# A change to a kernel

A Trainium2 kernel in Tile. Each change is traced through the code before it is run; then its result is given, and at the end why.

## The inputs

From the reference program:

~~~python
D_MODEL = 1024
BATCH = 1
SEQ = 256
DEPTH = 1
DEC_BATCH = 8
DEC_SEQ = 8
PAST_LEN = 2048
PAGE_SIZE = 128
N_META = 16
C_CONV = D_MODEL
CONF_W = 31
D_INNER = 2 * D_MODEL
M_HEADDIM = 64
M_HEADS = D_INNER // M_HEADDIM
M_GROUPS = 8
HPG = M_HEADS // M_GROUPS
M_STATE = 128
M_CONV_W = 4
CONV_DIM = D_INNER + 2 * M_GROUPS * M_STATE
SSD_CHUNK = 128
N_IN = 2 * C_CONV + D_INNER + CONV_DIM + M_HEADS + 2 * D_MODEL
PEER_HEADS = 8
N_KEYS = 128
N_EXPERTS = N_KEYS * N_KEYS
PEER_TOPK = 16
D_KEY = 256
PEER_BLOCK = 256
EPS = 1e-6
kernel_name = "hybrid_conformer_ssd_peer_step"
~~~

The reference program's inputs, by name, type and shape:

~~~text
x_prompt: float32 [1, 256, 1024]
x_sample: float32 [8, 8, 1024]
cache_conf: float32 [1, 8, 30, 1024]
cache_mconv: float32 [1, 8, 3, 4096]
state_ssm: float32 [1, 8, 32, 64, 128]
meta_tokens: float32 [16, 1024]
norm1_w: float32 [1, 1024]
w_in: float32 [1, 1024, 10272]
b_in: float32 [1, 10272]
conf_dw_w: float32 [1, 31, 1024]
conf_dw_b: float32 [1, 1024]
conf_ln_g: float32 [1, 1024]
conf_ln_b: float32 [1, 1024]
w_conf_out: float32 [1, 1024, 1024]
b_conf_out: float32 [1, 1024]
m_conv_w: float32 [1, 4, 4096]
m_conv_b: float32 [1, 4096]
dt_bias: float32 [1, 32]
A_log: float32 [1, 32]
D_skip: float32 [1, 32]
m_norm_w: float32 [1, 2048]
w_m_out: float32 [1, 2048, 1024]
w_o: float32 [1, 1024, 1024]
norm2_w: float32 [1, 1024]
peer_w_q: float32 [1, 1024, 2048]
peer_keys: float32 [1, 8, 2, 128, 128]
peer_u: float32 [1, 16384, 1024]
peer_v: float32 [1, 16384, 1024]
final_norm_w: float32 [1024]
~~~

## The kernel

This version passes the check below. Parts that the changes do not touch are left out, as marked.

~~~python
from contextlib import ExitStack
import numpy as np
import concourse.bass as bass
import concourse.tile as tile
from concourse import mybir
F32 = mybir.dt.float32
F32R = mybir.dt.float32r
BF = mybir.dt.bfloat16
F16 = mybir.dt.float16
I32 = mybir.dt.int32
U32 = mybir.dt.uint32
AF = mybir.ActivationFunctionType
OP = mybir.AluOpType
AX = mybir.AxisListType
D = 1024
KD = 8
TP = 272
NQ = 8
TS = 8
PJ = 512
T = TP + NQ * TS
# ... lines 22 to 28 left out
TILES = ((256, 80), (0, 128), (128, 128))
OTILES = ((256, 64), (0, 128), (128, 128))
PH = 8
NK = 128
# ... lines 33 to 35 left out
NGAT = 128
NX = 8
XQ = 128 // max(NX, 1)
ND = T2 - NGAT - NX
# ... lines 40 to 42 left out
HG = 4
# ... lines 44 to 48 left out
PW = 2
SB = 84
# ... lines 51 to 53 left out
LM = (0.05, 0.05, 0.1, 0.5, 0.999)
# ... lines 55 to 62 left out
PLACE = (42, 55)
LASTP = 126
XW = 70
# ... lines 66 to 87 left out
NCST = _cst_layout()
NCK = CST["segs"][0]
NCM = CST["tri"][0]
# ... lines 91 to 126 left out
    for t0 in (0, 128):
        m[:, t0:t0 + 128] = np.where(i[:, None] <= i[None, :], 0.0, -1e30)
    return m
def body(tc, ia, oa, stop=None):
    nc = tc.nc
    with ExitStack() as top:
        cp = top.enter_context(tc.tile_pool(name="cp", bufs=1))
        ps = top.enter_context(tc.tile_pool(name="ps", bufs=1, space=bass.MemoryType.PSUM))
# ... lines 135 to 137 left out
        xp = xs.enter_context(tc.tile_pool(name="xp", bufs=1, side=RIGHT))
        order = [None]
        pin = [True]
        def mm(*a_, **kw):
            i_ = nc.tensor.matmul(*a_, **kw)
            if pin[0]:
                tc.keep_in_program_order(i_)
        def tr(*a_):
            i_ = nc.tensor.transpose(*a_)
            if pin[0]:
                tc.keep_in_program_order(i_)
        def chain(i_):
            if order[0] is not None:
                tc.add_manual_dep(i_.ins, order[0], mybir.DependencyInfo(mybir.DependencyClass.NoSync,
                                                                         mybir.DependencyReason.DATA),
                                  reason="table order")
            order[0] = i_.ins.name
        chain(nc.scalar.preload_act_table_set("natural_log_exp_and_others"))
        xT = xp.tile([128, KD, T], F32, name="xT")
# ... lines 157 to 164 left out
        def V(name, j):
            o, n = VEC[name]
            return vec[:, o + j:o + j + 1]
# ... lines 168 to 173 left out
        ident = C("ident")
        ones = C("ones")
        def act(out, in_, f, **kw):
            i_ = nc.scalar.activation(out, in_, f, **kw)
            chain(i_)
            return i_
        def pj(name="pj"):
            return ps.tile([128, PJ], F32, name=name, tag="pj", bufs=3)[:, :T]
# ... lines 182 to 195 left out
        def split(h, l, src, on_pool=False, on_dve=False):
            (nc.vector.tensor_copy if on_dve else nc.scalar.copy)(h, src)
            (nc.gpsimd if on_pool else nc.vector).tensor_tensor(l, src, h.bitcast(F32), op=OP.subtract)
        def stack3(dst, src, n, pool, tag):
            w_ = src.shape[-1]
            r_ = pool.tile([128, T], F32, name="s3r", tag=tag, bufs=2)[:n, :w_]
# ... lines 202 to 210 left out
        def proj(out, w, act, first=True, last=True):
# ... lines 212 to 217 left out
            raw = wp.tile([128, KD, 128], F32, name="wraw", bufs=rb[0])
            nc.sync.dma_start(raw, src[i].rearrange("p (k m) -> p k m", m=128))
            h = wp.tile([128, KD, 128], F32R, name="wh", bufs=2)
# ... lines 221 to 226 left out
        lm, nw = [LM[3]], [NW0]
# ... lines 228 to 230 left out
            return ps.tile(shape, F32, name=name, tag="misc", bufs=2)
        wp = top.enter_context(tc.tile_pool(name="wp", bufs=1))
        mix = top.enter_context(ExitStack())
        mp = mix.enter_context(tc.tile_pool(name="mp", bufs=1))
        tp = mix.enter_context(tc.tile_pool(name="tp", bufs=1))
# ... lines 236 to 239 left out
        dp = dt_scope.enter_context(tc.tile_pool(name="dp", bufs=1))
# ... lines 241 to 244 left out
        cstm.append(mp.tile([128, NCM - NCK], F32, name="cstm"))
        cstm.append(dp.tile([128, NCST - NCM], F32, name="cstd"))
# ... lines 247 to 261 left out
        for i in range(3):
            r_ = wp.tile([128, KD, 128], F32, name="wraw", bufs=rb[0])
            nc.sync.dma_start(r_, ia["w_in"][(4, 5, 6)[i]].rearrange("p (k m) -> p k m", m=128))
            raws.append(r_)
            for n_, l_ in (("wh", whs), ("wl", wls)):
                l_.append(wp.tile([128, KD, 128], F32R, name=n_, bufs=2) if i < 2 else
# ... lines 268 to 292 left out
        on, _ = VEC["n1"]
# ... lines 294 to 302 left out
        keep(act(t, t, AF.Exp, scale=-0.5))
# ... lines 304 to 318 left out
        keep(act(e, e, AF.Exp, scale=-1.0))
# ... lines 320 to 333 left out
        ready = [ps.tile([128, PJ], F32, name="pj", tag="pj", bufs=3) for _ in range(3)]
# ... lines 335 to 355 left out
            pf = ps.tile([128, PJ], F32, name=name, tag="pj", bufs=3)
# ... lines 357 to 362 left out
        def spread_in(c0, n, src, rows=128, copy=nc.scalar.copy):
# ... lines 364 to 368 left out
        def step_sizes():
# ... lines 370 to 387 left out
            for i, (t0, L) in enumerate(TILES):
# ... lines 389 to 392 left out
                if i == 0:
                    sg = C("seg")
                    for q in range(9):
                        mm(p3[:, q], sg[:, q:q + 1].to_broadcast([128, 128]), dk[:, H:], start=True, stop=True)
# ... lines 397 to 401 left out
            act(wt_, p2[:, :, 1], AF.Exp)
            act(el, p3, AF.Exp)
# ... lines 404 to 412 left out
            keep(nc.vector.tensor_copy(identb, ident))
            fixed.extend((acs3, id3, mneg, identb))
            yield
        MCAT = MC + TP + NQ * (MC + TS)
        CCAT = CC + TP + NQ * (CC + TS)
        def samp(ap):
            return ap.rearrange("p (q c) -> p q c", q=NQ)
        def conv_long(cat, j, dst):
# ... lines 421 to 425 left out
            for w in range(CW):
                wv = V("conf_w", j * CW + w)
                to = dst if w == CW - 1 else acc
                for lo, hi, i_ in ((0, SQ, cat[:, w + NM:w + TP]), (SQ, T2, cs[:, :, w:w + TS])):
# ... lines 430 to 432 left out
                    if w == 0:
                        nc.scalar.activation(o, i_, AF.Identity, scale=wv, bias=V("conf_b", j))
                    else:
                        t = nc.vector.scalar_tensor_tensor(o, i_, wv, a_, op0=OP.mult, op1=OP.add)
                        if before is not None:
                            tc.declare_no_dep(t.ins, before.ins, reason="prompt and sample columns are disjoint")
                        before = t
            tc.cur_priority = at
        def conv_short(cat, j, dst, of):
            n = MCAT - MC
            o = of[:, :n]
            for w in range(MW):
                wv = V("m_w", j * MW + w)
                if w == 0:
                    nc.scalar.activation(o, cat[:, :n], AF.Identity, scale=wv, bias=V("m_b", j))
                else:
                    nc.vector.scalar_tensor_tensor(o, cat[:, w:w + n], wv, o, op0=OP.mult, op1=OP.add)
# ... lines 450 to 453 left out
        def ccopy(o, i):
            return (nc.scalar.copy if lm[0] != LM[3] else nc.gpsimd.tensor_copy)(o, i)
        def cat_fill(cat, hist, cache):
            nc.gpsimd.memset(cat[:, :hist], 0.0)
            cs = samp(cat[:, hist + TP:])
            i_ = ccopy(cs[:, :, :hist], samp(cache))
            if fills[0]:
                fills[0] -= 1
                keep(i_)
# ... lines 463 to 469 left out
        def xbc(g):
            tiles = [pair(F32, "xg"), None]
            def step(c_, j):
# ... lines 473 to 478 left out
                nc.scalar.activation(cpr[:, NM:], p[:, :SQ], AF.Identity, bias=V("b_in", 8 * g + c_))
                nc.scalar.activation(cpr[:, :NM], p[:, T2:], AF.Identity, bias=V("b_in", 8 * g + c_))
                nc.scalar.activation(csm, samp(p[:, SQ:T2]), AF.Identity, bias=V("b_in", 8 * g + c_))
                cat_save(cat, MC, mnew[:, j, :])
                conv_short(cat, j, tiles[c_ // 2][:, c_ % 2, :], pf[:, :MCAT])
            return tiles, [lambda c_=c_, j=j: step(c_, j) for c_, j in enumerate((2 * g, 2 * g + 1, 16 + g, 24 + g))]
        def zproj(g):
            sz = tp.tile([128, 2, T2], F32, name="sz", bufs=2)
            def step(b):
                p = project(8 * g + 6 + b, xo)[:, :T2]
                act(sz[:, b, :], p, AF.Silu, bias=V("b_in", 8 * g + 6 + b))
            return sz, [lambda b=b: step(b) for b in range(2)]
        def conf(j):
            pa = []
            def value():
                pa.append(project(8 * j + 4)[:, :T])
            def gated():
                pb = project(8 * j + 5)[:, :T]
                sg = tp.tile([128, T], F32, name="xnf", bufs=2)
                act(sg, pb, AF.Sigmoid, bias=V("b_in", 8 * j + 5))
# ... lines 499 to 502 left out
                ba, first = V("b_in", 8 * j + 4), (bool if j else keep)
                first(nc.vector.scalar_tensor_tensor(cpr[:, NM:], pa[0][:, :SQ], ba, sg[:, :SQ], op0=OP.add, op1=OP.mult))
                first(nc.vector.scalar_tensor_tensor(cpr[:, :NM], pa[0][:, T2:], ba, sg[:, T2:], op0=OP.add, op1=OP.mult))
                first(nc.vector.scalar_tensor_tensor(csm, samp(pa[0][:, SQ:T2]), ba, samp(sg[:, SQ:T2]), op0=OP.add, op1=OP.mult))
# ... lines 507 to 510 left out
                if 0 < j < G - 1:
                    nc.gpsimd.tensor_tensor(csum, csum, cb[:, j, :T2], op=OP.add)
# ... lines 513 to 518 left out
        def ssd(g, xg, bc, sz):
            BT, CT = bc[:, 0, :], bc[:, 1, :]
            st = sp.tile([128, NQ, 256], F32, name="st", bufs=2)
            nc.sync.dma_start(st, ia["state"][g])
# ... lines 523 to 526 left out
            def decay(r):
                h = 4 * g + r
                pb = ps.tile([128, T], F32, name="pdec", tag="y", bufs=2)[:, :T2]
                mm(pb, id3[:, h:h + 1].to_broadcast([3 * H, 128]), acs3[:, :T2], start=True, stop=False)
                mm(pb, identb, mneg[:, :T2], start=False, stop=True)
                for i, (t0, L) in enumerate(OTILES):
                    act(dec[:, r, t0:t0 + L], pb[:, t0:t0 + L], AF.Exp, bias=acs[i][:, h:h + 1])
            def growth(b):
                pb = ps.tile([128, T], F32, name="pdec", tag="y", bufs=2)[:, :T2]
                for r in range(2):
                    h = 4 * g + 2 * b + r
                    mm(pb[r * 64:(r + 1) * 64], id3[:, h:h + 1].to_broadcast([3 * H, 64]), acs3[:, :T2],
                       start=True, stop=True)
                act(e2[:, b], pb, AF.Exp)
            def decay_b(q):
                return el[:, q, 4 * g:4 * g + 4, None].to_broadcast([128, 4, P])
            def turn(i):
                p = misc([128, 384], "ptr")
                for c_, src in enumerate((xg[:, 0], xg[:, 1], BT)):
                    tr(p[:, c_ * 128:(c_ + 1) * 128], chunk(src, i, c_), ident)
                x_ = sp.tile([128, 384], F32, name=f"xt{i}")
                nc.scalar.copy(x_[:, 256:], p[:, 256:])
                nc.vector.tensor_tensor(r4(x_[:, :256]), r4(p[:, :256]),
                                        dtok[i][:, 4 * g:4 * g + 4, None].to_broadcast([128, 4, P]), op=OP.mult)
                w_ = sp.tile([128, 4, P], F32, name=f"wx{i}")
                nc.gpsimd.tensor_tensor(w_, r4(x_[:, :256]),
                                        wd[i][:, 4 * g:4 * g + 4, None].to_broadcast([128, 4, P]), op=OP.mult)
                xt.append(x_)
                wx.append(w_.rearrange("p r c -> p (r c)"))
            def inner(i):
                t0, L = OTILES[i]
                p = misc([128, 128], "pcb")
                mm(p[:, :L], chunk(BT, i, 2), CT[:, t0:t0 + L], start=True, stop=True)
                dv = dec[:, :, t0:t0 + L]
                nc.vector.tensor_tensor(dv, dv, p[:, None, :L].to_broadcast([128, 4, L]), op=OP.mult)
            def state(i):
# ... lines 563 to 567 left out
                else:
                    nc.gpsimd.tensor_tensor(r4(h_), r4(hs[-1]), decay_b(8 + i), op=OP.mult)
                    nc.vector.tensor_tensor(h_, h_, p, op=OP.add)
                hs.append(h_)
            def running():
                pq = misc([128, 256], "pq")
                for s_ in range(2):
                    for j in range(4):
                        mm(pq[32 * j:32 * j + 32], cz[:, 4 * s_ + j, :], st[:, 4 * s_ + j, :],
                           start=(s_ == 0), stop=(s_ == 1))
                nc.scalar.copy(oq, pq)
                for q in range(NQ):
                    nc.gpsimd.tensor_tensor(r4(st[:, q]), r4(st[:, q]), decay_b(q), op=OP.mult)
            def out(b):
                py = ps.tile([128, T], F32, name="py", tag="y", bufs=2)[:, :T2]
                po = ps.tile([128, T], F32, name="po", tag="y", bufs=2)[:, :T2]
                bs = slice(b * 128, b * 128 + 128)
                for i, (t0, L) in enumerate(OTILES):
                    for r in (2 * b, 2 * b + 1):
                        s = slice((r % 2) * 64, (r % 2) * 64 + 64)
                        mm(py[s, t0:t0 + L], xt[i][:, r * P:(r + 1) * P], dec[:, r, t0:t0 + L],
                                         start=True, stop=True)
                mm(po[:, SQ:], oq[:, bs], C("selq")[:, :S0], start=True, stop=True)
                for i in (1, 2):
                    t0, L = TILES[i]
                    mm(po[:, t0:t0 + L], hs[i - 1][:, bs], CT[:, t0:t0 + L], start=True, stop=True)
                y = xg[:, b, :T2]
                nc.vector.scalar_tensor_tensor(y, y, V("dskip", 2 * g + b), py, op0=OP.mult, op1=OP.add)
                yo = tp.tile([128, T], F32, name="yo", bufs=2)[:, :T2]
                nc.vector.tensor_tensor(yo, po, e2[:, b], op=OP.mult)
                nc.gpsimd.tensor_tensor(y, y, yo, op=OP.add)
                nc.gpsimd.tensor_tensor(y, y, sz[:, b, :], op=OP.mult)
            def update():
                four = [f() for _ in range(2) for f in (
                    lambda: misc([128, 512], "pst2"), lambda: ps.tile([128, PJ], F32, name="pst2", tag="pj", bufs=3))]
                for r in range(2):
                    for s_ in range(4):
                        t_ = slice(32 * s_, 32 * s_ + 32)
                        mm(four[s_][:, r * 256:(r + 1) * 256], Bm[t_, r], wx[0][t_], start=True, stop=True)
                for s_ in (1, 3, 0, 2):
                    sv = st[:, 2 * s_:2 * s_ + 2].rearrange("p q c -> p (q c)")
                    nc.vector.tensor_tensor(sv, sv, four[s_], op=OP.add)
# ... lines 610 to 622 left out
            for s_ in range(2):
                nc.scalar.copy(cz[:, 4 * s_:4 * s_ + 4, 8 * s_:8 * s_ + 8],
                               CT[:, SQ + 32 * s_:SQ + 32 * s_ + 32].rearrange("p (q t) -> p q t", q=4))
# ... lines 626 to 629 left out
            for r in (2, 0, 1):
                nc.scalar.activation(Bm[:, r], xt[0][:, 256:], AF.Copy, scale=C("segs")[:, r:r + 1])
# ... lines 632 to 647 left out
            nc.gpsimd.tensor_tensor(sq[0], sq[0], sq[1], op=OP.add)
            update()
            nc.sync.dma_start(oa["ssm_s"][g], st)
# ... lines 651 to 655 left out
            else:
                nc.vector.tensor_tensor(pgn, pgn, p[:G], op=OP.add)
            ygf.append(xg)
# ... lines 659 to 665 left out
        def gnorm(g, r24):
            p = ps.tile([128, T], F32, name="pgb", tag="y", bufs=2)[:, :T2]
            mm(p, id3[:, g:g + 1].to_broadcast([3 * H, 128]), r24, start=True, stop=True)
            for b in range(2):
                y = ygf[g][:, b, :T2]
                nc.vector.scalar_tensor_tensor(y, y, V("m_norm", 2 * g + b), p, op0=OP.mult, op1=OP.mult)
        def gsplit(g):
# ... lines 673 to 676 left out
            yg.append((yh, yl))
        def gate_tile(n):
# ... lines 679 to 684 left out
            if n == 10:
                idle.append(tp.tile([128, 2, T2], F32, name="sz", bufs=2))
            return idle[0][:, n - 10] if n < 12 else m2.tile([128, T2], F32, name="gx", bufs=4)
        idle = []
        def gate():
# ... lines 690 to 693 left out
            nc.scalar.activation(s, p, AF.Identity, bias=V("b_in", 64 + j))
            gates.append(s)
        ch = mp.tile([128, KD, T2], F32R, name="ch")
        cl = []
        def conf_out(j):
# ... lines 699 to 703 left out
            nc.vector.scalar_tensor_tensor(ga, p, V("b_co", j), ga, op0=OP.add, op1=OP.mult)
        gates, squares, normed, r24 = [], [], [], []
        def norm_mean():
# ... lines 707 to 711 left out
            for k in range(KD):
                nc.vector.tensor_tensor(cb[:, k, :T2], cb[:, k, :T2], mu, op=OP.subtract)
                sq = tp.tile([128, T2], F32, name="sq", bufs=4)
                nc.scalar.activation(sq, cb[:, k, :T2], AF.Square)
                if k:
                    nc.vector.tensor_tensor(squares[0], squares[0], sq, op=OP.add)
                else:
                    squares.append(sq)
        def norm_scale():
# ... lines 721 to 724 left out
            normed.append(rs)
        def norm_apply(ks):
            for k in ks:
                nc.vector.tensor_tensor(cb[:, k, :T2], cb[:, k, :T2], normed[0], op=OP.mult)
                act(cb[:, k, :T2], cb[:, k, :T2], AF.Silu, scale=V("ln_g", k), bias=V("ln_b", k))
            for k in ks:
                if k in (0, 1):
                    cl.append(tp.tile([128, CCAT], F32R, name="ccat", bufs=2)[:, :T2])
# ... lines 733 to 735 left out
                elif k > 5:
                    cl.append(tp.tile([128, MCAT], F32R, name="mcat", bufs=2)[:, :T2])
# ... lines 738 to 744 left out
        (tiles, steps), (sz, zsteps) = xbc(0), zproj(0)
        for n, f in enumerate(conf(0) + zsteps[:1] + steps + zsteps[1:]):
# ... lines 747 to 751 left out
        sp = ls.enter_context(tc.tile_pool(name="sp", bufs=1))
        cq = [mp.tile([128, T], F32, name="gs", bufs=6)[:, :256].rearrange("p (q c) -> p q c", q=NQ) for _ in range(2)]
        for c_ in cq:
            nc.vector.memset(c_, 0.0)
        oq = mp.tile([128, T], F32, name="gs", bufs=6)[:, :256]
        lm[0] = LM[0]
        old = iter(())
        for g in range(G):
# ... lines 760 to 763 left out
            else:
                lm[0] = LM[1]
# ... lines 766 to 768 left out
            for n, f in enumerate(tasks):
# ... lines 770 to 792 left out
        r24.append(gnorm_stats())
        lm[0] = LM[4]
        for j in range(2, 6):
            conf_out(j)
        lm[0] = LM[1]
# ... lines 798 to 805 left out
        lm[0] = LM[2]
        mh = m2.tile([128, KD, T2], F32R, name="mh")
        ml = m2.tile([128, KD, T2], F32R, name="ml")
        for j in range(KD):
# ... lines 810 to 814 left out
            for s in range(2):
                w = weight(ia["w_mo"], 2 * j + s)
                proj(p, w, lambda k: tuple(yg[4 * s + k // 2][c_][:, k % 2, :] for c_ in range(2)),
                     first=(s == 0), last=(s == 1))
            nc.vector.tensor_tensor(gb, p, gb, op=OP.mult)
            nc.vector.tensor_tensor(ga, ga, gb, op=OP.add)
            split(mh[:, j, :], ml[:, j, :], ga)
        for j in range(KD):
            w = weight(ia["w_o"], j)
            p = pj2()
            proj(p, w, rows(mh, ml))
            x1 = xT[:, j, :T2]
            nc.vector.tensor_tensor(x1, x1, p, op=OP.add)
            nc.scalar.activation(ah[:, j, :T2], x1, AF.Copy, scale=V("n2", j))
            nc.vector.scalar_tensor_tensor(al[:, j, :T2], x1, V("n2", j), ah[:, j, :T2].bitcast(F32),
                                           op0=OP.mult, op1=OP.subtract)
            if j == 0:
                nc.scalar.activation(csum[:, :T2], x1, AF.Square)
            else:
                sq = tp.tile([128, T2], F32, name="sq", bufs=4)
                nc.scalar.activation(sq[:, :T2], x1, AF.Square)
                if j < KD - 1:
                    nc.gpsimd.tensor_tensor(csum[:, :T2], csum[:, :T2], sq[:, :T2], op=OP.add)
        p = ps.tile([128, T], F32, name="pn2", tag="pb", bufs=1)
        nc.tensor.matmul(p[:, :T2], ones, csum[:, :T2], start=True, stop=False)
        nc.tensor.matmul(p[:, :T2], ones, sq[:, :T2], start=False, stop=True)
        o_ = VEC["conf_w"][0]
        rs2 = vec[:, o_:o_ + T2]
        rstd_of(rs2, p[:, :T2], D, tp)
        mix.close()
        nc.sync.dma_start(x1d, xT[:, :, NGAT:NGAT + ND])
        gp = top.enter_context(tc.tile_pool(name="gp", bufs=1))
        nd = gp.tile([128, KD, ND], F32, name="nd")
        ygat = gp.tile([NGAT, D], F32, name="ygat")
        x2m = gp.tile([NGAT, D], F32, name="x2m")
        gid = gp.tile([128, NCOL], I32, name="gid")
        ggw = gp.tile([128, NCOL], F32, name="ggw")
        scg = gp.tile([128, NCOL], F32, name="scg")
        i1T = gp.tile([128, ND], F16, name="i1T")
        i2T = gp.tile([128, ND], F16, name="i2T")
        gT = gp.tile([128, NP, ND], F16, name="gT")
        iorep = gp.tile([128, 128, 4], BF, name="iorep")
        nc.vector.tensor_copy(iorep, C("iota128")[:, :, None].to_broadcast([128, 128, 4]))
        iopw = gp.tile([128, 128, PW], F16, name="iopw")
        nc.vector.tensor_copy(iopw, C("iota128")[:, :, None].to_broadcast([128, 128, PW]))
# ... lines 860 to 866 stand in the diff
        qs = ExitStack()
        qp = qs.enter_context(tc.tile_pool(name="qp", bufs=1))
        def spread(row):
            u = gp.tile([128, 2 * D], F32, name="wuv", bufs=UV)[:, :D]
            nc.sync.dma_start(u, bass.AP(tensor=row.tensor, offset=row.offset, ap=[[0, 128], [1, D]]))
            return u
        n2r = spread(ia["n2row"])
        for c_ in range(2):
            p = misc([128, 512], "px")
            for k in range(4):
                nc.tensor.transpose(p[:NGAT, k * 128:(k + 1) * 128], xT[:, 4 * c_ + k, :NGAT], ident)
            nc.scalar.copy(ygat[:, c_ * 512:(c_ + 1) * 512], p[:NGAT])
        rsT = kp.tile([128, 4], F32, name="rsT")
# ... lines 880 to 890 stand in the diff
            xe = qp.tile([128, 128], F32, name="xe", bufs=2)
            nc.gpsimd.tensor_copy(xe.rearrange("p (q t) -> p q t", t=NX),
                                  rs2[:, None, E0:T2].to_broadcast([128, XQ, NX]))
            p = misc([128, 4], "prs")
            nc.tensor.matmul(p[:, 3:4], xe, ident[:, 0:1], start=True, stop=True)
            nc.scalar.copy(rsT[:, 3:4], p[:, 3:4])
            for c_ in range(2):
                p = misc([128, 512], "px")
                cs = slice(c_ * 512, c_ * 512 + 512)
                for k in range(4):
                    xe = qp.tile([128, 128], F32, name="xe", bufs=2)
                    nc.gpsimd.tensor_copy(xe.rearrange("p (q t) -> p q t", t=NX),
                                          xT[:, 4 * c_ + k, None, E0:T2].to_broadcast([128, XQ, NX]))
                    nc.tensor.transpose(p[:, k * 128:(k + 1) * 128], xe, ident)
                nc.scalar.copy(acce[:NX, cs], p[:NX])
                nc.vector.scalar_tensor_tensor(x2e[:, cs], p, rsT[:, 3:4], n2r[:, cs], op0=OP.mult, op1=OP.mult)
        keys = qp.tile([128, 16, NK], F32, name="keys")
        nc.sync.dma_start(keys, ia["keys"])
        def top16(vals, idx, v, h, late=False):
            L = v.shape[0]
            i_ = nc.vector.max(vals[:L, h, 0:8], v)
            if late:
                tc.add_manual_dep(i_.ins, early[0], mybir.DependencyInfo(mybir.DependencyClass.NoSync,
                                                                         mybir.DependencyReason.DATA),
                                  reason="gathered tokens first")
            nc.vector.max_index(idx[:L, h, 0:8], vals[:L, h, 0:8], v)
# ... lines 917 to 925 stand in the diff
            c = kp.tile([128, PH * 136], F32, name="cand", bufs=1)[:L]
            cf = c[:, :H_ * 136].rearrange("p (h n) -> p h n", h=H_)
            nc.vector.tensor_tensor(cf[:, :, :16], s2[:, :, 0, 0:1].to_broadcast([L, H_, 16]), s2[:, :, 1, :],
                                    op=OP.add)
            nc.vector.tensor_tensor(cf[:, :, 16:].rearrange("p h (a b) -> p h a b", b=8),
                                    s2[:, :, 0, 1:, None].to_broadcast([L, H_, 15, 8]),
                                    s2[:, :, 1, None, :8].to_broadcast([L, H_, 15, 8]), op=OP.add)
            return c, cf
        def table(L, H_, idx):
            sf = kp.tile([128, PH, 2, 16, 4], BF, name="sf", bufs=2)[:L, :H_]
            nc.vector.tensor_copy(sf.rearrange("p h c k t -> p (h c k) t"),
                                  idx.rearrange("p h k -> p (h k)")[:, :, None].to_broadcast([L, H_ * 32, 4]))
            return sf
        def places(L, H_, f):
            lo = kp.tile([128, PH * 16], U32, name="plo")[:L, :H_ * 16]
            rr = kp.tile([128, PH * 16], U32, name="prr")[:L, :H_ * 16]
            ab = [kp.tile([128, PH * 16], BF, name=f"pab{c_}")[:L, :H_ * 16] for c_ in range(2)]
            nc.vector.tensor_scalar(lo, f, 7, None, op0=OP.bitwise_and)
            nc.vector.tensor_scalar(rr, f, 3, None, op0=OP.logical_shift_right)
            nc.vector.tensor_scalar(ab[0], rr, 1.0, 0.0, op0=OP.subtract, op1=OP.max)
            nc.vector.tensor_scalar(ab[1], rr, 1.0, 8.0, op0=OP.is_equal, op1=OP.mult)
            nc.vector.tensor_tensor(ab[1], ab[1], lo, op=OP.add)
            return ab
        def look(out, L, H_, at, sf, half, c):
            e = c.bitcast(BF)[:, :H_ * 256].rearrange("p (g a t) -> p g a t", a=16, t=4)
            nc.vector.tensor_tensor(e, at.rearrange("p (g t) -> p g t", t=4)[:, :, None, :].to_broadcast(
                [L, H_ * 4, 16, 4]), iorep[:L, None, :16].to_broadcast([L, H_ * 4, 16, 4]), op=OP.is_equal)
            m = e.rearrange("p (h q) a t -> p h q (a t)", h=H_)
            nc.vector.tensor_tensor(m, m, sf[:, :, half].rearrange("p h k t -> p h (k t)")[:, :, None].to_broadcast(
                [L, H_, 4, 64]), op=OP.mult)
            for w in (8, 4, 2):
                nc.vector.tensor_tensor(e[:, :, :w], e[:, :, :w], e[:, :, w:2 * w], op=OP.add)
            nc.vector.tensor_tensor(out.rearrange("p (g t) -> p g t", t=4), e[:, :, 0], e[:, :, 1], op=OP.add)
        early = []
        def heads(h0):
            hs_ = slice(h0, h0 + HG)
            cs = slice(16 * h0, 16 * (h0 + HG))
            sf = table(128, HG, si[0][:, 2 * h0:2 * h0 + 2 * HG])
            c, cf = candidates(128, HG, sv[0].rearrange("p (h c) k -> p h c k", c=2)[:, hs_])
            for h in range(HG):
                top16(cv0, ci0, cf[:, h], h0 + h)
            ab = places(128, HG, ci0.rearrange("p h k -> p (h k)")[:, cs])
            pk = kp.tile([128, 2, HG * 16], F32, name="pkh")
            for half in range(2):
                look(pk[:, half], 128, HG, ab[half], sf, half, c)
            idf = kp.tile([128, HG * 16], F32, name="idh")
            nc.vector.scalar_tensor_tensor(idf, pk[:, 0], float(NK), pk[:, 1], op0=OP.mult, op1=OP.add)
            early.append(nc.vector.tensor_copy(gid[:, cs], idf).ins.name)
            g_ = kp.tile([128, HG, 16], F32, name="gh")
            nc.vector.tensor_tensor(g_, cv0[:, hs_], cv0[:, hs_, 0:1].to_broadcast([128, HG, 16]), op=OP.subtract)
            act(g_, g_, AF.Exp, scale=rsT[:, 0:1])
            sm = kp.tile([128, HG], F32, name="smh")
            nc.vector.tensor_reduce(sm, g_, axis=AX.X, op=OP.add)
            nc.vector.reciprocal(sm, sm)
            nc.vector.tensor_tensor(ggw[:, cs].rearrange("p (h k) -> p h k", k=16), g_,
                                    sm[:, :, None].to_broadcast([128, HG, 16]), op=OP.mult)
        COLS = list(range(XAT)) + list(range(NPICK, NCOL)) + list(range(XAT, NPICK))
        pend = {}
        ustep, vstep = [], []
        def gather(c):
            u = gp.tile([128, 2 * D], F32, name="wuv", bufs=UV)
            i_ = nc.gpsimd.indirect_dma_start(out=u, out_offset=None, in_=ia["peer_uv"],
                                              in_offset=bass.IndirectOffsetOnAxis(ap=gid[:, c:c + 1], axis=0))
            steps = ustep + vstep
            if len(steps) > LEAD:
                tc.add_manual_dep(i_.ins, steps[-1 - LEAD], mybir.DependencyInfo(mybir.DependencyClass.Sync,
                                                                          mybir.DependencyReason.DATA),
                                  reason="rows after blocks")
            return u
        def ahead(n):
            for i_ in range(n, min(n + (DEEP if len(vstep) <= HB else NEAR), NCOL)):
                if i_ not in pend:
                    pend[i_] = gather(COLS[i_])
# ... lines 999 to 1004 stand in the diff
            proj(p[:, :T2], w, rows(ah[:, :, :T2], al[:, :, :T2]))
            qT = qTs[j % 3]
# ... lines 1007 to 1017 stand in the diff
                heads(j // 2 - HG + 1)
            if j == 2 * HG - 1:
                ahead(0)
        qs.close()
        xs.close()
        s0p = top.enter_context(tc.tile_pool(name="s0p", bufs=1, side=RIGHT))
        Sm = [s0p.tile([128, SB, ND], F32, name="S0")]
        def Sv(b):
            return Sm[b // SB][:, b % SB, :]
# ... lines 1027 to 1085 stand in the diff
            nc.vector.tensor_copy(ggw[:, NPICK:], back[:, 1])
        def pick_dot(n):
            ahead(n)
            c, u = COLS[n], pend[n]
# ... lines 1090 to 1096 stand in the diff
            a_ = ygat if c < NPICK else acce
            nc.vector.scalar_tensor_tensor(a_, u[:, D:], scg[:, c:c + 1], a_, op0=OP.mult, op1=OP.add)
        def group_sum():
            for c_ in range(2):
                p = misc([128, 512], "pgo")
                cs = slice(c_ * 512, c_ * 512 + 512)
                nc.tensor.matmul(p[:NX], C(f"sel{NX}"), acce[:, cs], start=True, stop=True)
                nc.scalar.copy(x2e[:NX, cs], p[:NX])
        def pick_row(n):
            if NX and n == XAT - 9:
                extra_columns()
            if n < NCOL:
                pick_dot(n)
            if n:
                pick_sum(n - 1)
            if NX and n == XAT + NCOL - NPICK + GLAG:
                group_sum()
        ops = [(2.6, lambda n=n: pick_row(n)) for n in range(NCOL + 1)]
        def take(n):
            t = ops[:n]
            del ops[:n]
            return t
        def mixin(a_, b_):
            out, na, nb = [], len(a_), len(b_)
            for q, t in enumerate(a_):
                out.append(t)
                out += b_[q * nb // na:(q + 1) * nb // na]
            return out
        t1, t2 = topk_tasks(1), topk_tasks(2)
        bg = mixin(t1[:-1] + t2[:-5] + t1[-1:] + t2[-5:-1], take(NU[0] - 4)) + take(4) + t2[-1:]
        class Feed:
            def __init__(self, tasks, steps):
                self.tasks, self.rate, self.credit = list(tasks), sum(c for c, _ in tasks) / steps, 0.0
            def step(self):
                self.credit += self.rate
                while self.tasks and self.credit > 0:
                    c, f = self.tasks.pop(0)
                    self.credit -= c
                    f()
# ... lines 1136 to 1144 left out
        def block(src, i):
            raw = ring()
            nc.sync.dma_start(raw, src[i])
            return raw.rearrange("p (k m) -> p k m", k=KD)
        def u_block(b):
            raw = block(ia["uT"], b)
            tag, nb = (("pj", 3), ("y", 2), ("pj", 3), ("y", 2), ("pj", 3), ("pb", 1))[b % 6]
            p = ps.tile([128, PJ], F32, name="pj", tag=tag, bufs=nb)[:, :T]
            for k in range(KD):
                i_ = nc.tensor.matmul(p[:, :ND], raw[:, k, :], nd[:, k, :], start=(k == 0), stop=(k == KD - 1))
            ustep.append(i_.ins.name)
            nc.scalar.activation(Sv(b), p[:, :ND], AF.Gelu)
        def after(i_, name):
            tc.add_manual_dep(i_.ins, name, mybir.DependencyInfo(mybir.DependencyClass.NoSync,
                                                                 mybir.DependencyReason.DATA), reason="paced")
        def g_step(half, t):
            c0, n = half * HB, HB
            oh = s1p.tile([128, GT * ((NP + 1) * 64 + 128)], F16, name="oh", bufs=OH)
            A = oh[:, :(NP + 1) * n * GT].rearrange("p (q u i t) -> p q u i t", q=NP + 1, u=GT // PW, t=PW)
            B = oh[:, (NP + 1) * n * GT:((NP + 1) * n + 128) * GT].rearrange("p (u i t) -> p u i t", u=GT // PW, t=PW)
            def tb(v, m):
                return v[:, t:t + GT].rearrange("p (u t) -> p u t", t=PW)[:, :, None, :].to_broadcast(
                    [128, GT // PW, m, PW])
            def io(i0, m):
                return iopw[:, None, i0:i0 + m].to_broadcast([128, GT // PW, m, PW])
# ... lines 1170 to 1174 left out
            for q in range(GT):
                for c_ in range(NP):
                    i_ = nc.tensor.matmul(pg[:, q, :], B[:, q // PW, :, q % PW], A[:, c_, q // PW, :, q % PW],
                                          start=(c_ == 0), stop=(c_ == NP - 1))
                    if q == c_ == 0:
                        steps, at = (vstep, 1) if half else (ustep, HB + 1)
                        after(i_, steps[min(len(steps) - 1, at + t * (HB - 4) // ND)])
            for S_, s0, i0, i1 in (((Sm[0], 0, 0, n),) if half == 0 else ((Sm[0], HB, 0, SB - HB), (Sm[1], 0, SB - HB, n))):
# ... lines 1183 to 1185 left out
        def g_tasks(half):
            return [(2.8, lambda t=t: g_step(half, t)) for t in range(0, ND, GT)]
# ... lines 1188 to 1193 left out
        s1p = top.enter_context(tc.tile_pool(name="s1p", bufs=1))
        Sm.append(s1p.tile([128, 128 - SB, ND], F32, name="S1"))
# ... lines 1196 to 1200 left out
        va = [ps.tile([128, PJ], F32, name=f"va{a}", tag=tg, bufs=nb)[:, :2 * ND].rearrange("p (a t) -> p a t", a=2)
              for a, (tg, nb) in enumerate((("y", 2), ("y", 2), ("pb", 1), ("pj", 3)))]
        xr = []
        for k0, n in ((0, 5), (5, 3)):
            r_ = ring()[:, :n * ND].rearrange("p (k t) -> p k t", t=ND)
            nc.sync.dma_start(r_, x1d[:, k0:k0 + n])
            xr += [r_[:, k] for k in range(n)]
        for k in (0, 1, 4, 5, 6, 7, 2, 3):
            nc.tensor.matmul(va[k // 2][:, k % 2], ident, xr[k], start=(k % 2 == 0), stop=False, skip_group_check=True)
        fin = []
        def finish(tiles, load):
            n = len(tiles)
            rs = gp.tile([128, 4, n], F32, name="frs", bufs=2)
            o = [wp.tile([128, D], F32, name="wraw", bufs=rb[0]) for _ in tiles]
            for a, (src, t0, _) in enumerate(tiles):
                nc.scalar.activation(o[a][:, :512], src[0], AF.Square, accum_out=rs[:, 0, a:a + 1])
                nc.vector.tensor_copy(o[a][:, 512:], src[1])
                nc.vector.scalar_tensor_tensor(o[a][:, 512:], o[a][:, 512:], 1.0, src[1], op0=OP.mult, op1=OP.mult,
                                               accum_out=rs[:, 1, a:a + 1])
            nc.vector.tensor_tensor(rs[:, 2], rs[:, 0], rs[:, 1], op=OP.add)
            if load:
                tc.keep_in_program_order(nc.scalar.preload_act_table_set("natural_log_exp_and_others"))
            rstd_of(rs[:, 3], rs[:, 2], D, gp, load=False)
            for a, (src, t0, L) in enumerate(tiles):
                r_, f_ = rs[:, 3, a:a + 1], fin[0]
                for c_ in range(2):
                    cs = slice(c_ * 512, c_ * 512 + 512)
                    if a == 0 and c_ == 0:
                        nc.scalar.activation(o[a][:, cs], src[c_], AF.Copy, scale=r_)
                        nc.gpsimd.tensor_tensor(o[a][:, cs], o[a][:, cs], f_[:, cs], op=OP.mult)
                    else:
                        nc.vector.scalar_tensor_tensor(o[a][:, cs], src[c_], r_, f_[:, cs], op0=OP.mult, op1=OP.mult)
                    (nc.sync if c_ else nc.scalar).dma_start(oa["y"][t0:t0 + L, cs], o[a][:L, cs])
        def v_block(b):
            raw = block(ia["vE"], b)
            for k in range(KD):
                i_ = nc.tensor.matmul(va[k // 2][:, k % 2], raw[:, k, :], Sv(b), start=False, stop=(b == 127),
                                      skip_group_check=True)
                if k == 0:
                    vstep.append(i_.ins.name)
                    if b > LASTP:
                        tc.keep_in_program_order(i_)
        def finish_dense():
            yd = gp.tile([128, KD, ND], F32, name="nd")
            sqd = gp.tile([128, KD, ND], F32, name="sqd", tag="wuv", bufs=UV)
            pr = pj("prd")
            for k in range(KD):
                tc.keep_in_program_order(nc.scalar.activation(sqd[:, k], va[k // 2][:, k % 2], AF.Square))
                nc.tensor.matmul(pr[:, :ND], ones, sqd[:, k], start=(k == 0), stop=(k == KD - 1))
                tc.keep_in_program_order(
                    nc.vector.tensor_scalar(yd[:, k], va[k // 2][:, k % 2], fn[:, k:k + 1], None, op0=OP.mult))
            rs = gp.tile([128, ND], F32, name="rsd")
            rstd_of(rs, pr[:, :ND], D, gp, load=False)
            for k in range(0, KD, 2):
                eng, q = ((nc.vector, nc.sync), (nc.vector, nc.scalar))[k // 2 % 2]
                eng.tensor_tensor(yd[:, k:k + 2], yd[:, k:k + 2], rs[:, None, :].to_broadcast([128, 2, ND]), op=OP.mult)
# ... lines 1257 to 1263 left out
        for b in range(HB, 128):
            v_block(b)
            feed.step()
            if b == LASTP:
                feed.drain()
                fin.append(spread(ia["fnorm"]))
                finish([((y_[:, :512], y_[:, 512:]), t0, L) for y_, t0, L in
                        ((ygat, 0, NGAT),) + (((x2e, NGAT, NX),) if NX else ())], True)
        finish_dense()
def layout(i):
# ... lines 1274 to 1304 left out
    put("n2", feat(f["norm2_w"][0]))
# ... lines 1306 to 1308 left out
    return dict(
        xT=x.T.reshape(8, 128, T).transpose(1, 0, 2),
# ... lines 1311 to 1320 left out
        keys=f["peer_keys"][0].reshape(16, 128, 128).transpose(2, 0, 1),
# ... lines 1322 to 1331 left out
OUT_SHAPES = dict(y=(NGAT + NX, D), yd=(128, KD, ND), conf=(8, 128, 270), mconv=(128, 32, 27), ssm_p=(G, 128, 256), ssm_s=(G, 128, NQ, 256))
def unlayout(r):
    y = np.concatenate([r["y"][:NGAT], r["yd"].transpose(2, 1, 0).reshape(ND, D), r["y"][NGAT:]], 0)
# ... lines 1335 to 1341 left out
def kernel(**inputs):
# ... lines 1343 to 1347 left out
    ia = {k: nc.dram_tensor(f"in_{k}_dram", v.shape, mybir.dt.from_np(v.dtype), kind="ExternalInput").ap()
# ... lines 1349 to 1354 left out
~~~

## The check

Each version is built for the chip and then run in the instruction-level simulator with its race detector on. The run must end, and the outputs must be finite and agree with the reference within bounds. A version can fail by a data race, a semaphore race, a deadlock, NaN or inf, wrong values, a read of memory that it has not written, or a refusal by the build. The simulator fills memory that was never written with NaN and refuses most reads of bytes that still belong to an earlier tile. Tile gives a tile its slot at its first write; tiles of one tag take their slots in the order in which the code first writes them, while other ready work may be reordered; a deadlock over slots is found when the kernel is built.

## Change 1, to the kernel above

~~~diff
--- before.py
+++ after.py
@@ -860,7 +860,7 @@
         if NX:
             x2e = gp.tile([128, D], F32, name="x2e")
             acce = gp.tile([128, D], F32, name="acce")
-            xig = gp.tile([64, 2, NK], F32, name="xig")
+            xig = gp.tile([128, 2, NK // 2], F32, name="xig")
             xigd = dr.tile([XQ, NX, 2, NCOL - NPICK], F32, name="xigd")
         ks = ExitStack()
         kp = ks.enter_context(tc.tile_pool(name="kp2", bufs=1))
@@ -880,11 +880,18 @@
         p = misc([128, 4], "prs")
         for i, (t0, L) in enumerate(KTILES):
             nc.tensor.matmul(p[:L, i:i + 1], rs2[:, t0:t0 + L], ident[:, 0:1], start=True, stop=True)
+            if i == 2:
+                nc.tensor.matmul(p[64:, i:i + 1], rs2[:, t0:t0 + L], ident[:, 0:1], start=True, stop=True)
+                L = 128
             nc.scalar.copy(rsT[:L, i:i + 1], p[:L, i:i + 1])
-        nc.vector.scalar_tensor_tensor(x2m, ygat, rsT[:, 0:1], n2r, op0=OP.mult, op1=OP.mult)
-        for k in range(KD):
-            nc.vector.scalar_tensor_tensor(nd[:, k, :], xT[:, k, NGAT:NGAT + ND], V("n2", k), rs2[:, NGAT:NGAT + ND],
-                                           op0=OP.mult, op1=OP.mult)
+        def expert_inputs():
+            nc.scalar.activation(x2m, ygat, AF.Copy, scale=rsT[:, 0:1])
+            nc.gpsimd.tensor_tensor(x2m, x2m, n2r, op=OP.mult)
+            for k in range(KD):
+                nc.scalar.activation(nd[:, k], xT[:, k, NGAT:NGAT + ND], AF.Copy, scale=V("n2", k))
+                if k % 2:
+                    nk = nd[:, k - 1:k + 1]
+                    nc.gpsimd.tensor_tensor(nk, nk, rs2[:, None, NGAT:NGAT + ND].to_broadcast([128, 2, ND]), op=OP.mult)
         def extra_tokens():
             E0 = NGAT + ND
             nc.gpsimd.memset(acce, 0.0)
@@ -917,9 +924,10 @@
             nc.vector.match_replace(v, vals[:L, h, 0:8], v, -3.0e38)
             nc.vector.max(vals[:L, h, 8:16], v)
             nc.vector.max_index(idx[:L, h, 8:16], vals[:L, h, 8:16], v)
-        sv = [kp.tile([128, 16, 16], F32, name=f"sv{i}") for i in range(3)]
-        si = [kp.tile([128, 16, 16], U32, name=f"si{i}") for i in range(3)]
-        sall = kp.tile([128, 2, 16, NK], F32, name="sall")
+        heads_of = (PH, PH, PH // 2)
+        sv = [kp.tile([128, 2 * n, 16], F32, name=f"sv{i}") for i, n in enumerate(heads_of)]
+        si = [kp.tile([128, 2 * n, 16], U32, name=f"si{i}") for i, n in enumerate(heads_of)]
+        sall = [None] + [kp.tile([128, 2 * n, NK], F32, name=f"sall{n}") for n in heads_of[1:]]
         cv0 = kp.tile([128, PH, 16], F32, name="cv0")
         ci0 = kp.tile([128, PH, 16], U32, name="ci0")
         def candidates(L, H_, s2):
@@ -999,6 +1007,7 @@
         qTs = [qp.tile([128, 384], F32, name=f"qT{i}") for i in range(3)]
         for t in qTs:
             nc.gpsimd.memset(t[:, T2:], 0.0)
+        lm[0] = 0.0
         for j in range(16):
             w = weight(ia["w_q"], j)
             p = pj()
@@ -1007,11 +1016,14 @@
             nc.scalar.copy(qT[:, :T2], p[:, :T2])
             p = misc([128, 3, NK], "psc")
             for i, (t0, L) in enumerate(KTILES):
-                nc.tensor.matmul(p[:, i], qT[:, t0:t0 + 128], keys[:, j, :], start=True, stop=True)
-                s_ = sall[:, i - 1, j] if i else kp.tile([128, NK], F32, name="sco", bufs=9)
-                nc.scalar.copy(s_[:L], p[:L, i])
+                n, up = 2 * heads_of[i], 64 * (j // (2 * heads_of[i]))
+                nc.tensor.matmul(p[:, i], qT[:, t0 - up:t0 - up + 128], keys[:, j, :], start=True, stop=True)
+                s_ = sall[i][:, j % n] if i else kp.tile([128, NK], F32, name="sco", bufs=9)
+                scored = nc.scalar.copy(s_[up:up + L], p[up:up + L, i]).ins.name
                 if i == 0:
                     top16(sv[i], si[i], s_[:L], j)
+            if j == 4:
+                expert_inputs()
             if j == EXTRA:
                 extra_tokens()
             if j % (2 * HG) == 2 * HG - 1:
@@ -1027,59 +1039,65 @@
         bg = []
         def topk_tasks(i):
             t0, L = KTILES[i]
+            nh, Lt, L = heads_of[i], L, 128
             cv = kp.tile([128, PH, 16], F32, name="cv", bufs=2)
             ci = kp.tile([128, PH, 16], U32, name="ci", bufs=2)
             out = []
             st = {}
-            for j in range(16):
-                out.append((1.3, lambda j=j: top16(sv[i], si[i], sall[:L, i - 1, j], j, late=j > 5)))
+            for j in range(2 * nh):
+                out.append((1.3, lambda j=j: top16(sv[i], si[i], sall[i][:, j], j, late=i == 2 or j > 5)))
             def cand():
-                st["sf"] = table(L, PH, si[i][:L])
-                st["c"], st["cand"] = candidates(L, PH, sv[i][:L].rearrange("p (h c) k -> p h c k", c=2))
+                st["sf"] = table(L, nh, si[i])
+                st["c"], st["cand"] = candidates(L, nh, sv[i].rearrange("p (h c) k -> p h c k", c=2))
             out.append((2.4, cand))
-            for h in range(PH):
+            for h in range(nh):
                 out.append((1.3, lambda h=h: top16(cv, ci, st["cand"][:, h], h)))
             def pick(half):
                 if half == 0:
-                    st["ab"] = places(L, PH, ci[:L].rearrange("p h k -> p (h k)"))
-                st[half] = kp.tile([128, PH * 16], F32, name=f"pick{half}", bufs=2)
-                look(st[half][:L], L, PH, st["ab"][half], st["sf"], half, st["c"])
+                    st["ab"] = places(L, nh, ci[:, :nh].rearrange("p h k -> p (h k)"))
+                st[half] = kp.tile([128, PH * 16], F32, name=f"pick{half}", bufs=2)[:, :nh * 16]
+                look(st[half], L, nh, st["ab"][half], st["sf"], half, st["c"])
             out.append((5.0, lambda: pick(0)))
             out.append((4.0, lambda: pick(1)))
             def soft():
-                g_ = kp.tile([128, PH, 16], F32, name="gsm", bufs=2)
-                nc.vector.tensor_tensor(g_[:L], cv[:L], cv[:L, :, 0:1].to_broadcast([L, PH, 16]), op=OP.subtract)
-                nc.scalar.activation(g_[:L], g_[:L], AF.Exp, scale=rsT[:L, i:i + 1])
-                sm = kp.tile([128, PH], F32, name="sm", bufs=2)
-                nc.vector.tensor_reduce(sm[:L], g_[:L], axis=AX.X, op=OP.add)
-                nc.vector.reciprocal(sm[:L], sm[:L])
-                nc.vector.tensor_tensor(g_[:L], g_[:L], sm[:L, :, None].to_broadcast([L, PH, 16]), op=OP.mult)
+                g_ = kp.tile([128, PH, 16], F32, name="gsm", bufs=2)[:, :nh]
+                nc.vector.tensor_tensor(g_, cv[:, :nh], cv[:, :nh, 0:1].to_broadcast([L, nh, 16]), op=OP.subtract)
+                nc.scalar.activation(g_, g_, AF.Exp, scale=rsT[:, i:i + 1])
+                sm = kp.tile([128, PH], F32, name="sm", bufs=2)[:, :nh]
+                nc.vector.tensor_reduce(sm, g_, axis=AX.X, op=OP.add)
+                nc.vector.reciprocal(sm, sm)
+                nc.vector.tensor_tensor(g_, g_, sm[:, :, None].to_broadcast([L, nh, 16]), op=OP.mult)
                 st["g"] = g_.rearrange("p a b -> p (a b)")
             out.append((1.0, soft))
             def place():
-                n_ = min(L, NGAT + ND - t0)
+                n_ = min(Lt, NGAT + ND - t0)
                 p = misc([128, 3, 128], "pix")
                 for c_, v in enumerate((st[0], st[1], st["g"])):
-                    i_ = nc.tensor.transpose(p[:, c_, :L], v[:L], ident[:L, :L])
-                    tc.add_manual_dep(i_.ins, ustep[PLACE[i - 1]], mybir.DependencyInfo(mybir.DependencyClass.NoSync,
-                                                                              mybir.DependencyReason.DATA),
-                                      reason="behind the block")
+                    for r_ in ((slice(0, 128),) if i == 1 else (slice(0, 64), slice(64, 128))):
+                        if i == 1:
+                            i_ = nc.tensor.transpose(p[:, c_], v, ident)
+                        else:
+                            i_ = nc.tensor.matmul(p[r_, c_, :64], v[r_], ident[r_, r_], start=True, stop=True)
+                        tc.add_manual_dep(i_.ins, ustep[PLACE[i - 1]], mybir.DependencyInfo(
+                            mybir.DependencyClass.NoSync, mybir.DependencyReason.DATA), reason="behind the block")
                 cs = slice(t0 - NGAT, t0 - NGAT + n_)
                 nc.vector.tensor_copy(i1T[:, cs], p[:, 0, :n_])
                 nc.vector.tensor_copy(i2T[:, cs], p[:, 1, :n_])
                 nc.vector.tensor_scalar(gT[:, 0, cs], p[:, 2, :n_], GS, None, op0=OP.mult)
                 nc.vector.scalar_tensor_tensor(gT[:, 1, cs], p[:, 2, :n_], GS, gT[:, 0, cs], op0=OP.mult,
                                                op1=OP.subtract)
-                if n_ < L:
-                    nc.vector.scalar_tensor_tensor(xig[:L, 0], st[0][:L], float(NK), st[1][:L], op0=OP.mult, op1=OP.add)
-                    nc.vector.tensor_copy(xig[:L, 1], st["g"][:L])
+                if n_ < Lt:
+                    nc.vector.scalar_tensor_tensor(xig[:, 0], st[0], float(NK), st[1], op0=OP.mult, op1=OP.add)
+                    nc.vector.tensor_copy(xig[:, 1], st["g"])
             out.append((2.5, place))
             return out
         def extra_columns():
             m = NCOL - NPICK
-            src = xig[ND - 128:ND - 128 + NX].rearrange("t c (q m) -> t c q m", m=m)
-            for c_ in range(2):
-                after(nc.sync.dma_start(xigd[:, :, c_].rearrange("q t m -> t q m"), src[:, c_]), ustep[XW])
+            for up in (0, 64):
+                src = xig[up + ND - 128:up + ND - 128 + NX].rearrange("t c (q m) -> t c q m", m=m)
+                for c_ in range(2):
+                    after(nc.sync.dma_start(xigd[up // m:(up + 64) // m, :, c_].rearrange("q t m -> t q m"), src[:, c_]),
+                          ustep[XW])
             back = gp.tile([128, 2, m], F32, name="xback")
             after(nc.sync.dma_start(back, xigd.rearrange("q t c m -> (q t) c m")), ustep[XR])
             nc.vector.tensor_copy(gid[:, NPICK:], back[:, 0])
@@ -1090,7 +1108,9 @@
             w = scg[:, c:c + 1]
             nc.vector.scalar_tensor_tensor(u[:, :D], u[:, :D], 1.0, x2m if c < NPICK else x2e,
                                            op0=OP.mult, op1=OP.mult, accum_out=w)
-            nc.scalar.activation(w, w, AF.Gelu)
+            i_ = nc.scalar.activation(w, w, AF.Gelu)
+            tc.add_manual_dep(i_.ins, scored, mybir.DependencyInfo(mybir.DependencyClass.NoSync,
+                                                                   mybir.DependencyReason.DATA), reason="scores first")
             nc.scalar.activation(w, w, AF.Copy, scale=ggw[:, c:c + 1])
         def pick_sum(n):
             c, u = COLS[n], pend.pop(n)
~~~

### Trace

1. Hunks in order.
   - `xig` goes from [64,2,128] to [128,2,64], 1024 to 512 bytes per partition.
   - `prs` gains a matmul into `p[64:, 2:3]`, and the `rsT` copy for i=2 covers 128 rows.
   - `x2m` and `nd` move into `expert_inputs()`, called at j==4, on ScalarE and GpSimd.
   - `sv`, `si` and `sall` are sized by `heads_of = (8, 8, 4)`.
   - `lm[0] = 0.0` is set before the query loop.
   - The score matmul uses a shifted `qT` window, and its copy writes rows `up:up+L`.
   - `topk_tasks` runs on 128 rows with `nh` heads. `place` uses 64x64 matmuls for i=2.
   - `extra_columns` writes `xigd` in two halves.
   - The Gelu in `pick_dot` gets an order edge to `scored`.

2. Sizes. TP=272 and NM=16 give SQ=256. T2 is 256+64=320, ND = 320-128-8 = 184, XQ=16. `KTILES` is left out. The uses fit (0,128), (128,128), (256,64), because the old `xig` had 64 rows and `n_ < L` selects the last tile. The count m = NCOL-NPICK must be 8, since `back` is [128,2,m] and XQ·m must hold 128 picks.

3. `rsT`. At i=2, does `rs2[:, 256:320]` fit `p[64:, 2:3]`? The stationary operand has 64 columns, the output has 64 rows from partition 64, and N=1. This is a column tile at 64, a legal start. Its `start=True` clears the written bits of quadrants 2 and 3 in that bank, but not data. No group there accumulates, and columns 0 and 1 keep their values. The copy then reads `p[:128, 2:3]`, with both halves written. Row 64+r receives the factor of token 256+r, the same as row r.

4. `expert_inputs`. Are its sources alive at j=4? `n2r` lives in a `wuv` slot, and the first gathers are traced by `ahead(0)` at j == 7, after this read. `xT` is in `xp`, closed by `xs.close()` after the loop. `rs2` and `V("n2", k)` share `vec`, and the replaced lines read both after `rs2` was written. `ygat` is filled before the loop and first accumulated in `pick_sum`. For k=1 the pair is `nd[:, 0:2]`, for k=7 it is `nd[:, 6:8]`; k=0..7 makes four pairs and covers every row once. The broadcast is [128,2,184], equal to `nk`. GpSimd sees only SBUF. AF.Copy with a per-partition scale appears elsewhere in the kernel, and the Trainium skill (ScalarE: Activation LUTs) says copy sits in every table set. First readers, `u_block` and `pick_dot`, come after the loop.

5. Score loop by hand.
   - j=0, i=2: n=8, up=0, the window is `qT[:, 256:384]`. Columns 320:384 were cleared by the memset. Rows 0..63 go to `sall[2][:, 0]`.
   - j=7: up=0, slot 7.
   - j=8: up=64, window 192:320, so output row 64 is column 256. The copy takes `p[64:128, 2]` to `sall[2][64:128, 0]`.
   - j=15: slot 7, upper rows.
   - i=0 and i=1: n=16, so up=0 for all j and L=128.

   Every row of the eight slots is written before `top16(..., sall[2][:, j], j)` reads it. The pair index j%8 gives head h%4 and half c, so the upper rows hold heads 4..7 in order.

6. Space. `sall` falls from 16384 to 8192+4096 bytes per partition. `sv2`, `si2` and `xig` shrink too. Nothing grows; names `sall8` and `sall4` are distinct.

7. Top-k for i=2. `si[2]` flattens to 128 = H_·32. `cf` is [128,4,136]. `look` uses 4·256 = 1024 bf16 elements of `c`, which has 8·136·4 bytes. `places` receives [128,64], and the picks are sliced to 64 columns. `cv` and `ci` are read only for `:nh`, and those are the four heads written. `g_` slices heads first, so (a b) remains contiguous. All widths agree at 64.

8. `place`, i=2. For r_=0:64, `v[0:64]` is [64 tokens, 64 picks] and the identity is `ident[0:64, 0:64]`. The output `p[0:64, c_, :64]` is picks by tokens. For r_=64:128 the identity block is again on the diagonal, and the output lands in rows 64..127, which are picks 64..127. The product is `lhsT.T @ I`, so `i1T`, `i2T` and `gT` keep their row order. n_ = min(64, 312-256) = 56, within the 64 written columns. fp32 products with an identity keep indices below 128 and small weights.

9. Do these two matmuls collide in PSUM? Their row tiles are 0 and 64 and the bank is the same. The Trainium skill (PSUM) quotes the vendor that different row tiles may not access one bank at the same time, while its measured error is for one bank and one quadrant. Here row tile 0 writes quadrants 0 and 1 and row tile 64 writes quadrants 2 and 3, with no shared quadrant. Two matmuls of one row tile, c_=0 then c_=1, stay in program order. By the strict vendor wording this remains a hazard; by the measured rule it does not fire. The passing `update()` gives each row tile its own tile, which keeps the doubt open, as no printed line separates the two here.

10. Pacing. t2 falls from 29 to 17 tasks. `t2[:-5]` is eight scores, `cand` and three head tasks; `t2[-5:-1]` is the last head, two picks and `soft`. Is `ustep[42]` present when place 1 is traced? It is task 40 of 45, with 60.3 of the 74.1 cost units before it, and the interleaved ops advance in near proportion. That is about 0.8 of the feed. The feed must already outlast step 55 for place 2, and if it had only about 64 steps, 0.8 of them would be 51. The feed's step count is left out, but a margin appears. `cand` has one buffer, and t1's `look` calls precede t2's `cand`.

11. `extra_columns`. up=0 reads rows 56..63, up=64 reads rows 120..127: tokens 312..319 in both. Each source is [8,2,64] viewed as q=8, m=8. Destinations are `xigd[0:8]` and `xigd[8:16]`, disjoint and covering all 16, for c_=0 and 1. `xig` is written on all 128 rows in place 2. Tile orders the read into `back` after all four writes through the tracked DRAM tile.

12. `scored`. Its last value is the copy at j=15, i=2, on ScalarE. The Gelu is on the same engine and traced later, and that copy depends on no pick. No cycle follows. For i=2, `late` points at `early[0]`, already filled.

13. `lm[0] = 0.0` reaches `weight`, whose use is left out. Values 0.05 to 0.999 are accepted; zero is new, and the lines do not settle what it does.

14. Weighing. No certain fault was found. The riskiest new access is the pair of matmuls into `p[r_, c_, :64]`, closed by `r_` keeping them in disjoint quadrants, with the vendor's bank-wide wording as residual risk for a bank conflict. The unseen use of `lm` and the feed margin are smaller risks. The version is expected to pass.

Verdict before the run: it passes the check (chance of passing: 76 in 100).

### Result

The version passed the check. It also gave the right result on a Trainium2 chip.

## Why change 1 passed

A near version deadlocked:

~~~text
DeadlockException: Deadlock detected!
Tile sall_6675 (needed by I-6728, InstTensorCopy from kernel.py::1022) is waiting for a slot of tag 'sall' (without tag= or offset=, a tile's tag is its name) of pool 'kp2' (bufs=1); all of that tag's slots are held by sall_6674.
Tile xe_7231 (needed by I-7232, InstTensorCopy from kernel.py::909) is waiting for a slot of tag 'xe' (without tag= or offset=, a tile's tag is its name) of pool 'qp' (bufs=2); all of that tag's slots are held by xe_7222, xe_7228.
Tile psc_6806 (needed by I-6807, InstMatmult from kernel.py::1020) is waiting for a slot of tag 'misc' of pool 'ps' (bufs=2); all of that tag's slots are held by psc_6716, psc_6761.
[cut]
~~~

From that version to this one:

~~~diff
--- before.py
+++ after.py
@@ -928,5 +928,5 @@
         sv = [kp.tile([128, 2 * n, 16], F32, name=f"sv{i}") for i, n in enumerate(heads_of)]
         si = [kp.tile([128, 2 * n, 16], U32, name=f"si{i}") for i, n in enumerate(heads_of)]
-        sall = [None] + [kp.tile([128, 2 * n, NK], F32, name="sall") for n in heads_of[1:]]
+        sall = [None] + [kp.tile([128, 2 * n, NK], F32, name=f"sall{n}") for n in heads_of[1:]]
         cv0 = kp.tile([128, PH, 16], F32, name="cv0")
         ci0 = kp.tile([128, PH, 16], U32, name="ci0")
~~~

The easiest break is the pair of score tiles. At j=0 the loop writes `sall[1][:, 0]` and then `sall[2][:, 0]`, and both tiles stay live: `top16(sv[i], si[i], sall[i][:, j], j, ...)` reads them only in tasks built after the query loop. Two live tiles therefore need two slots. `name=f"sall{n}"` with n = 8 and 4 gives the tags `sall8` and `sall4`, each with its own slot in the bufs=1 pool.

The near version named both `sall`. Its message says `sall_6675`, needed by the copy I-6728, waits while `sall_6674` holds the only slot. That copy is the i=2 score copy. Without it the `psc` tile cannot be released. `psc_6716` and `psc_6761` then hold both `misc` slots, and `psc_6806` waits. Later score matmuls cannot run, so the copies that fill the rest of `sall[1]` cannot run either; its later readers wait and it is never released. The `xe` wait is likely a consequence of the same block. The rule comes from the message (a tile's tag is its name) and from the slot counts in the code. The deadlock was found at build, so that version has no program for a chip.

The trace in hindsight. Step 6 touched the deciding fact with "names `sall8` and `sall4` are distinct", but as a remark on space; it never said that both tiles are live together in a bufs=1 pool. Recounted, one count in step 10 is off by one: 28 tasks of t1 and 12 of t2 come before place 1, so it is the 41st of the 45 tasks, not task 40; the 60.3 of 74.1 cost units is right. The run and the chip result settle the doubt of step 9 for this kernel: the two row tiles write disjoint quadrants of one bank. `update()` is weak evidence there, since its outputs span all partitions of each tile. Step 10 rested on the unseen feed step count and its "about 64", and step 13 on the unseen use of `lm`; both doubts ended without failure. Step 2 inferred the left-out `KTILES`. Step 14 ranked the matmul pair as riskiest and passed over the slots.

To carry over. When one tile is split into several made in a comprehension, check that tiles live together have different names or tags or enough bufs, because in Tile the default tag is the name and a bufs=1 pool gives one slot per tag unless the tile sets its own bufs.
